# A change to a kernel

A Trainium2 kernel in raw Bass. Each change is traced through the code before it is run; then its result is given, and at the end why.

## The inputs

From the reference program:

~~~python
D_MODEL = 1024
BATCH = 1
SEQ = 256
DEPTH = 1
GLA_HEADS = 4
GLA_DK = 128
GLA_DV = 256
GLA_RANK = 16
GLA_TAU = 16.0
GLA_CHUNK = 64
GLA_QK = GLA_HEADS * GLA_DK
GLA_V = GLA_HEADS * GLA_DV
SGU_GROUPS = 8
SGU_CH = D_MODEL // SGU_GROUPS
SGU_W = SGU_GROUPS * SGU_CH
SGU_CHUNK = 128
PEER_HEADS = 8
PEER_NKEYS = 128
PEER_NEXP = PEER_NKEYS * PEER_NKEYS
PEER_DQ = 256
PEER_TOPK = 16
PEER_BLOCK = 128
EPS = 1e-6
IN_SIZES = (GLA_QK, GLA_QK, GLA_V, GLA_V, GLA_RANK, SGU_W, SGU_W, D_MODEL, D_MODEL)
IN_WIDTH = sum(IN_SIZES)
IN_SPLITS = [int(s) for s in np.cumsum(IN_SIZES)[:-1]]
DEPTH_2 = 2
GRID_W = 64
CTX_LEN = 256
ROPE_THETA = 10000.0
Q_BLOCK = 128
MLA_HEADS = 4
MLA_Q_RANK = 256
MLA_KV_RANK = 128
MLA_NOPE = 64
MLA_ROPE = 32
MLA_V = 64
DIFF_HEADS = 4
DIFF_QK = 32
DIFF_V = 2 * DIFF_QK
GQA_HEADS = 8
GQA_KV_HEADS = 2
GQA_DIM = 64
GQA_GROUP = GQA_HEADS // GQA_KV_HEADS
MIX_WIDTH = MLA_HEADS * MLA_V + DIFF_HEADS * DIFF_V + GQA_HEADS * GQA_DIM
def setup_inputs(seed=0):
    out = dict(first_inputs(seed))
    for name, value in second_inputs(seed + 1).items():
        if name != "x":
            out[name + "_2"] = value
    return out
def setup_inputs(seed=0):
    import zlib
    import numpy as np
    out = dict(_drawn_inputs(seed))
    spreads = {}
    factors = {'b_ada': 4.124,
     'norm1_w': 8.0,
     'w_alpha_up': 2.741,
     'b_alpha': 8.0,
     'gla_norm_w': 8.0,
     'sgu_ln_w': 8.0,
     'sgu_ln_b': 8.0,
     'sgu_b': 8.0,
     'norm2_w': 8.0,
     'peer_w_q': 8.0,
     'peer_keys1': 8.0,
     'peer_keys2': 8.0,
     'peer_down': 8.0,
     'peer_up': 8.0,
     'final_norm_w': 2.899,
     'g_attn_pre_2': 2.919,
     'g_mla_q_2': 8.0,
     'g_mla_kv_2': 6.572,
     'lambda_q2_2': 4.18,
     'lambda_k2_2': 7.059,
     'g_diff_sub_2': 24.616,
     'g_gqa_q_2': 8.0,
     'g_gqa_k_2': 8.0,
     'g_ffn_post_2': 2.893,
     'g_attn_post_2': 4.615,
     'lambda_q1_2': 8.0,
     'lambda_k1_2': 8.0}
    for name, (base, spread) in spreads.items():
        noise = np.random.default_rng([zlib.crc32(name.encode()), seed]).standard_normal(out[name].shape)
        drawn = base * np.exp(spread * noise) if base else spread * noise
        out[name] = __import__('jax').numpy.asarray(drawn.astype(out[name].dtype))
    for name, factor in factors.items():
        out[name] = (out[name] * factor).astype(out[name].dtype)
    return out
~~~

## The kernel

This version passes the check below. Parts that the changes do not touch are left out, as marked.

~~~python
import itertools
from contextlib import ExitStack
import numpy as np
import concourse.bass as bass
from concourse import mybir
ALU = mybir.AluOpType
ACT = mybir.ActivationFunctionType
AX = mybir.AxisListType
F32 = mybir.dt.float32
F32R = mybir.dt.float32r
U32 = mybir.dt.uint32
P = 128
# ... lines 13 to 56 left out
    def at(self, *key):
        return self.known.get(key, ("start", 1)) if self.counting else self.known[key]
# ... lines 59 to 61 left out
        self.stage, self.own, self.passed = "start", None, {}
    def wait_ge(self, *at):
        for p in at:
            if p is not None and self.passed.get(p[0], 0) < p[1]:
                self.passed[p[0]] = p[1]
                self.e.wait_ge(self.points.sem(p[0]), p[1])
# ... lines 68 to 70 left out
        self.own = (name, self.points.count[name])
        return sem, by
STAGE = {
    "sil": "mod", "sil2": "mod", "sil3": "mod", "mods": "mod", "A1": "mod", "A2": "mod",
    "norm_a": "norm", "norm_b": "norm", "nT": "norm",
# ... lines 76 to 82 stand in the diff
}
def chunk_keys(step):
    kind, a = step[0], step[1:]
    halves = lambda *k, n=1024: [k + ((c * n, (c + 1) * n),) for c in range(2)]
    if kind == "ada":
        return [a[0] + (a[1], (0, 1024))]
    if kind == "qk":
# ... lines 90 to 97 stand in the diff
        return [("peer", a[0], (0, 1024))]
    if kind == "pu":
        return [("peer", a[0], (1024, 2048))]
    if kind == "pj":
        l, s, j = a
        return halves("win2k", l, n=640) if j == 7 else halves("win2", l, j)
    if kind == "op":
        return halves("wout2", a[0], a[2])
    if kind == "fh":
        return [("ffn", a[0], 2 * a[2] + a[3], (0, 1024))]
    if kind == "fy":
# ... lines 109 to 112 left out
def qkv_steps(l, s, full):
# ... lines 114 to 117 left out
    out += [("lr1", l, s, "k"), ("lr2", l, s, "k", 0), ("lr2", l, s, "k", 1), ("kpe", l, s)]
    out += [(n, l, s) for n in ("gn_a", "gn_b", "gn_c", "gn_d")]
    out += [("tr", l, s, "ka", i) for i in range(2)] + [("pj", l, s, 3)]
    if full:
        out += [("lr1", l, s, "q"), ("lr2", l, s, "q", 0), ("lr2", l, s, "q", 1), ("qpe", l, s)]
    out += [("tr", l, s, n, i) for n in (("kk", "pg", "qa") if full else ("kk",)) for i in range(2)]
    out += [("pj", l, s, j) for j in ((1, 2) if full else (2,))]
    return out + [("rd", l, s)] + [("tr", l, s, "pd", i) for i in range(2)]
def qkv_diff_first(l, s):
    t = (l, s, "a")
    first = [("nT", t, i, k) for i in range(2) for k in range(2)] + [("pj", l, s, 1), ("pj", l, s, 2), ("rd", l, s)]
    first += [("pj", l, s, 3)] + [("tr", l, s, "pd", i) for i in range(2)]
    rest = [("pj", l, s, 7), ("pj", l, s, 4), ("scl", l, s, "k"), ("pj", l, s, 5), ("lr1", l, s, "k")]
    heads = [("tr", l, s, n, i) for n in ("kk", "pg") for i in range(2)]
    keys = [("lr2", l, s, "k", i) for i in range(2)] + [("kpe", l, s)]
    turned = [("tr", l, s, "ka", i) for i in range(2)]
    queries = [("lr2", l, s, "q", i) for i in range(2)] + [("qpe", l, s)]
    if s:
        rest += [("pj", l, s, 6)] + keys + [("gn_a", l, s), ("pj", l, s, 0), ("scl", l, s, "q")] + turned
        rest += [("gn_b", l, s), ("lr1", l, s, "q")] + queries + [("gn_c", l, s), ("gn_d", l, s)]
        return first, rest + heads + [("tr", l, s, "qa", i) for i in range(2)], []
    rest += [("pj", l, s, 0)] + keys + [("scl", l, s, "q"), ("pj", l, s, 6)] + turned + [("lr1", l, s, "q"), ("gn_a", l, s)]
    rest += queries + [("gn_b", l, s)] + [("tr", l, s, "qa", i) for i in range(2)]
# ... lines 141 to 145 left out
UNITS = make_units()
# ... lines 147 to 173 left out
COST = {"nT": 0.5, "pj": 5.8, "lr1": 0.6, "lr2": 1.0, "tr": 0.6, "as": 1.0, "at": 0.5, "av": 1.5,
        "op": 5.8, "fh": 2.9, "fy": 2.8, "pd": 2.9, "pu": 2.8, "scl": 0.5, "rd": 1.0,
        "norm_a": 3.0, "norm_b": 4.0, "norm_k": 3.0, "an_a": 3.0, "an_b": 4.0, "peer_out": 3.0, "ada": 1.5}
def weave(a, b):
# ... lines 178 to 181 left out
    while i < len(a) or j < len(b):
        if j == len(b) or (i < len(a) and da / ta <= db / tb):
            out.append(a[i])
            da += ca[i]
            i += 1
        else:
            out.append(b[j])
# ... lines 189 to 191 left out
def make_plan():
    first, l0, l1 = ("ada",), ("ada2", 0), ("ada2", 1)
    fill = ada_steps(first, range(16, 48)) + [("A2",)]
    late = ada_steps(l0, range(16)) + [("mods", 0, "a")] + ada_steps(l0, range(16, 48))
    last = ada_steps(l1, range(48))
    plan = [("sil",)] + ada_steps(first, range(6)) + [("norm_a", "h1")] + ada_steps(first, range(6, 12))
    plan += [("norm_b", "h1")] + ada_steps(first, range(12, 16)) + [("A1",), ("mix_in",)]
    plan += [("nT", "h1", i, k) for i in range(2) for k in range(2)] + [("alr",)]
    plan += [("qk", j) for j in range(4)] + [("z",)]
# ... lines 201 to 203 left out
    mix += [("sv", 0), ("decay", 4), ("sv", 1), ("decay", 5), ("sv", 2), ("sv", 3)]
    mix += [("ktT", i) for i in range(2)] + [("su", 0), ("ln", 0)] + [("AT", i) for i in range(2)]
    mix += [("S", 0, 0), ("S", 0, 1), ("su", 1), ("ln", 1), ("S", 1, 0), ("S", 1, 1), ("su", 2), ("ln", 2)]
    mix += [("S", 2, 0), ("S", 2, 1), ("su", 3), ("ln", 3)]
    mix += [("o", i, j) for i in range(2) for j in range(2)] + [("on",), ("r", 0)]
    mix += [("sgu", i, j) for i in range(2) for j in range(2)]
    mix += [("r", j) for j in range(1, 4)] + [("ga", j) for j in range(4)] + [("gb", j) for j in range(4)]
# ... lines 211 to 221 stand in the diff
    early = [("pe", j, q) for j in range(NA) for q in range(4)]
    def soon(k, parts=4):
        got, early[:] = early[:k * parts], early[k * parts:]
        return got
    plan += [("top_in",), ("norm_a", "h2"), ("norm_b", "h2")]
    plan += [("nT", "h2", i, k) for i in range(2) for k in range(2)]
    for h in range(8):
        plan += [("wq", h)] + [("t16", h - 1, 0)] * (h > 0) + soon(1, 2) + [("t16", h - 1, 1)] * (h > 0) + soon(1, 2)
        plan += [("sc", h)]
    plan += soon(1) + [("t16", 7, 0)] + soon(1) + [("t16", 7, 1), ("IF",)]
    for i in range(2):
        plan += [("cand", i)] + soon(2)
        for q in range(4):
            plan += [("top2", i, q)] + soon(3 if q < 3 else 2)
        for q, tiles in enumerate((2, 2, 2, 2, 1, 1)):
            plan += [("pick", i, q)] + soon(tiles)
        plan += [("selT", i)]
    rest, n = len(early), 0
    plan += [("oh", 0), ("oh", 1), ("oh", 2)]
    for t in range(128):
        plan += [("g", t)] + [("oh", t + 3)] * (t + 3 < 128)
        while n < rest and (n + 1) * 128 <= (t + 1) * rest:
            plan += soon(1, 1)
            n += 1
    peer = [("pm", SEQ[0])]
    def tile(kind, k, given):
        return [(kind, SEQ[k])] if given else []
    for k in range(P + LAG):
        kept = k < NA
        peer += tile("pl", k + 2, k + 2 < NA) + tile("pd", k, NA <= k < P)
        peer += tile("pm", k + 1, k + 1 < NA) + tile("ph", k - 1, NA < k <= P)
        peer += tile("pu", k - LAG, k >= LAG)
        peer += tile("ph", k, kept) + tile("pm", k, NA <= k < P)
        peer += [("sil2", 0)] * (k == 2) + [("sil3", 0)] * (k == 6)
        peer += take(k >= 10 and (k % 5 == 0 if k < NA else k > 102 or k % 2 == 0))
    cut = peer.index(("pd", 102))
# ... lines 258 to 260 left out
    peer += late + [("mods", 0, "f")]
    plan += peer[:cut] + weave(peer[cut:], ctx)
# ... lines 263 to 267 left out
    plan += weave(chain + first, weave(others1, rows1[:mla1]) + rows1[mla1:])
    plan += [("vt", 0)] + weave(others, rows[:mla]) + weave(heads, rows[mla:gqa]) + rows[gqa:-16] + [("gB", 0, 1, "a"), ("sil2", 1)] + rows[-16:]
    out0, out1, pre1 = out_steps(0, 0), out_steps(0, 1), pre_steps(0, 1)
    plan += out0[:1] + out1[:3] + [("sil3", 1)] + out1[3:] + out0[2:3] + pre1[:2] + out0[3:4] + pre1[2:]
    side = weave(ffn_steps(0, 1), last[:24])
    plan += weave(out0[1:2] + out0[4:] + pre_steps(0, 0), side[:-14]) + side[-14:] + [("mods", 1, "a")]
    kv1 = qkv_steps(1, 1, False)
    ffn = weave(ffn_steps(0, 0)[:-3], last[24:]) + [("mods", 1, "f")]
    plan += ffn[:60] + weave(ffn[60:], [("norm_k", (1, 1, "a")), ("norm_b", (1, 1, "a"))] + kv1[:4])
    chain = [("fo", 0, 0), ("an_a", 0, 0, "f"), ("an_b", 0, 0, "f"), ("norm_k", (1, 0, "a")), ("norm_b", (1, 0, "a"))]
    first, others, heads = qkv_diff_first(1, 0)
    plan += chain[:1] + kv1[4:5] + chain[1:2] + kv1[5:6] + chain[2:3] + kv1[6:8] + chain[3:] + kv1[8:-4] + first[:4]
    plan += kv1[-4:-2] + first[4:5] + kv1[-2:] + first[5:]
    rows = attend_steps(1, 0)
    mla, gqa = rows.index(("as", 1, 0, 16)), rows.index(("as", 1, 0, 24))
    plan += [("vt", 1)] + weave(others, rows[:mla]) + weave(heads, rows[mla:gqa]) + rows[gqa:]
    return plan + out_steps(1, 0) + pre_steps(1, 0) + ffn_steps(1, 0) + [("done",)]
SEQ = [NA - 2, NA - 1] + list(range(NA - 2)) + list(range(NA, P))
PLAN = make_plan()
ORDER, CHUNKS = [], {}
for _step in PLAN:
    _keys = chunk_keys(_step)
    CHUNKS[_step] = list(range(len(ORDER), len(ORDER) + len(_keys)))
# ... lines 291 to 293 left out
SPLIT_NO = {n: k for k, n in enumerate(SPLITS)}
# ... lines 295 to 297 left out
def program(nc, dram, out_d, xs_d, as_d, vec_d, T):
    with ExitStack() as st:
        T.begin(nc, st)
        def sb(name, words, dt=F32, where=st):
            return where.enter_context(nc.sbuf_tensor(name, [P, words], dt))
        def v2(ap, a):
# ... lines 304 to 315 stand in the diff
        HCH, HCL = sb("HCH", 2048, F32R), sb("HCL", 2048, F32R)
        bk = [st.enter_context(nc.psum_tensor(f"bk{i}", [P, 512], F32)) for i in range(8)]
        H = ((v2(HH[:, :], 8), v2(HL[:, :], 8)), (v2(HCH[:, :], 8), v2(HCL[:, :], 8)))
        col = {n: cols[:, o:o + w] for n, (o, w) in COLS.items()}
        con = {n: cons[:, o:o + w] for n, (o, w) in CONS.items()}
# ... lines 321 to 336 left out
        def ps(*key):
            return bk[T.bank.get(key, 0)][:, :]
# ... lines 339 to 341 left out
        X3 = v2(X, 2)
# ... lines 343 to 351 left out
        turned_mod = {"peer": MOD[:, 40:48], 0: MOD[:, 48:144], 1: MOD[:, 144:192]}
        vec_at = {"peer": TMP[:, 1024:1152], 0: TMP[:, 2560:2688], 1: TMP[:, 2560:2688]}
        turned_ab = {0: AB[:, 32:96], 1: AB[:, 96:128]}
        VECS = {"peer": (1, 160)}
# ... lines 356 to 375 left out
        qT, kT, vt = room(1024), room(1024), room(2048)
# ... lines 377 to 382 left out
        sv, su = room(2048), room(2048)
        ktT, AT = room(1024), room(1024)
        S = [room(1024) for _ in range(3)]
# ... lines 386 to 390 left out
        gB1 = lnw
        spot["n"] = 0
        keys = room(256)
        xn2, ht2 = room(2048), room(2048)
# ... lines 395 to 399 left out
        IF = room(512)
# ... lines 401 to 491 left out
        def score_in(l, s, n):
            kind, h, i, u = UNITS[n]
# ... lines 494 to 529 left out
        for step in PLAN:
# ... lines 531 to 562 left out
        def gpsimd_program(e):
# ... lines 564 to 577 left out
            def sil2(l):
                if l == 0:
                    pool.wait_ge(T.at("full", ("g", 63)), T.at("kept", NA - 3), T.at("hl", ("peer", NA - 2)),
                                 T.at("hl", ("peer", NA - 1)))
                else:
                    pool.wait_ge(T.at("out", ("dT", 0, 0)), T.at("vm", 0), T.at("vec", 0))
# ... lines 584 to 603 left out
            def ln(n):
# ... lines 605 to 608 left out
            def top_in():
                pool.wait_ge(T.at("x1", 3), T.at("full", ("wout", 3)))
                load("keys", keys, dram["keys"][:, :])
                e.dma_start(xs_d[:, :], X).then_inc(*T.up("d_xs", 16, [("saved",)]))
            def turn_rows(l):
                pool.wait_ge(T.at("out", ("vt", l)))
                n = turned_mod[l].shape[1]
                if l == "peer":
                    e.dma_start(vec_d[1, 160:168, :], vec_at[l][0:n, :]).then_inc(*T.up("d_peer", 16, [("vec", "peer")]))
# ... lines 618 to 621 left out
            def row_of(key, dst):
                l, a = VECS[key]
                pool.wait_ge(*[T.at("vec", "peer")] if key == "peer" else [T.at("vm", l), T.at("vec", l)])
# ... lines 625 to 634 left out
            def c_in():
                pool.wait_ge(T.at("mul", ("peer", 99)), T.at("saved"))
# ... lines 637 to 667 left out
        def scalar_program(e):
            act = Engine(e, "act", T)
            def A(out, in_, func, *points, bias=0.0, scale=1.0, accum=None):
                if accum is None:
                    ins = e.activation(out, in_, func, bias=bias, scale=scale)
                else:
                    ins = e.activation(out, in_, func, bias=bias, scale=scale, accum_out=accum)
                ins.then_inc(*act.up(*points))
# ... lines 676 to 689 left out
            def turn_hi(key, Hs, i, k):
                act.wait_ge(T.at("full", key))
                A(Hs[0][:, 4 * k:4 * k + 4, i * P:(i + 1) * P], v2(ps(*key), 4), ACT.Copy, ("turned",) + key)
# ... lines 693 to 708 left out
            def nT(t, i, k):
# ... lines 710 to 713 left out
                ht3, Hs = v2(n["ht"], 8), H[n["s"]]
# ... lines 715 to 746 left out
            def project(kind, dst, func):
                def evac(j):
                    key = (kind, j)
# ... lines 750 to 752 left out
            def gate_(kind, func):
                def evac(j):
                    key, n = (kind, j), {"r": 0, "ga": 4, "gb": 8}[kind] + j
# ... lines 756 to 765 left out
            def ln(n):
# ... lines 767 to 769 left out
            def o_(i, j):
                act.wait_ge(T.at("o", i, j))
                dst = o[:, i * 1024 + j * 512:i * 1024 + (j + 1) * 512]
                for m in range(2):
                    n = i * 4 + 2 * j + m
                    act.wait_ge(act.own)
                    A(xn[:, m * 256:(m + 1) * 256], dst[:, m * 256:(m + 1) * 256], ACT.Square, ("so",),
                      accum=stat(16, 8)[:, n:n + 1])
            def gB1_(h):
# ... lines 779 to 785 stand in the diff
                    act.wait_ge(T.at("full", ("sc", h - 2)))
                A(qh[h % 2], ps("wq", h), ACT.Copy, ("out", ("wq", h)))
            def sc(h):
                act.wait_ge(T.at("full", ("sc", h)))
                A(SC[:, h * 512:(h + 1) * 512], ps("sc", h), ACT.Copy, ("out", ("sc", h)))
# ... lines 791 to 795 left out
            def selT(i):
                key = ("selT", i)
# ... lines 798 to 816 left out
            def hidden_free(key):
                n, slots = hidden[key], 4 if key[0] == "peer" else 3
# ... lines 819 to 832 left out
            def pl(j):
                act.wait_ge(T.at("kept", j), T.at("full", ("g", 63)))
                hidden_free(("peer", j))
                e.dma_start(hid_act(("peer", j)), as_d[j]).then_inc(*T.up(f"d_again{hidden[('peer', j)] % 4}", 16, [("gelu", j)]))
# ... lines 837 to 855 left out
            def pj(l, s, j):
# ... lines 857 to 863 left out
                elif j in (4, 5):
                    if (l, s) != (1, 1):
                        act.wait_ge(T.at("full", ("tr", l, s, "pd", 1)))
# ... lines 867 to 881 left out
            def lr1(l, s, n):
# ... lines 883 to 886 left out
                if n == "q":
                    act.wait_ge(T.at("full", ("lr2", l, s, "k", 1)))
                for k in range(kc):
                    A(aT3[:, k, :], ps(*key)[:, k * 256:(k + 1) * 256], ACT.Identity, ("out", key), scale=gcol[:, k:k + 1])
            def lr2(l, s, n, i):
                if n == "q":
                    key = ("lr2", l, s, n, i)
                    act.wait_ge(T.at("full", key), T.at("full", ("tr", l, s, "ka", 1)))
                    A(QS[(l, s)]["KA"][:, i * 384:(i + 1) * 384], ps(*key)[:, 0:384], ACT.Copy, ("out", key))
            def tr_(l, s, n, i):
                key = ("tr", l, s, n, i)
# ... lines 898 to 901 left out
            def as_(l, s, n):
# ... lines 903 to 909 left out
            def at(l, s, n):
                key, W = ("at", l, s, n), 256 if s else 512
                g, i = head_of(n), UNITS[n][2]
                act.wait_ge(T.at("full", key))
                if g >= 2:
                    act.wait_ge(T.at("pv", l, s, g - 2))
                A(weights_t(l, s, g)[:, :, i * P:(i + 1) * P], v2(ps(*key)[:, 0:W], W // P), ACT.Copy, ("out", key))
            def ao(l, s, p):
                key = ("av", l, s, p)
                act.wait_ge(T.at("full", key))
                A(H[s][0][:, block_of(p), :], ps(*key)[:, 0:256], ACT.Copy, ("turned",) + key)
            def ad(l, s, p):
                key = ("av", l, s, p)
                act.wait_ge(T.at("full", key))
                A(v2(QS[(l, s)]["Yf"], 2)[:, p + 2, :], ps(*key)[:, 0:256], ACT.Copy, ("out", key))
            def dT(l, s):
# ... lines 926 to 935 stand in the diff
                key = ("op", l, s, j)
                act.wait_ge(T.at("full", key))
                for i in range(2):
                    A(QS[(l, s)]["junk"][:, 512 * j + 256 * i:512 * j + 256 * i + 256], ps(*key)[:, i * 256:(i + 1) * 256], ACT.Square,
                      *([("squared", key), ("an_s", l, s, "a")] if i else []), accum=stat(40 + 4 * i + j, 1, s))
            def an_b(l, s, k):
                for i in range(2):
                    act.wait_ge(T.at("x3" if i else "x3a", l, s, k))
                    A(v2(QS[(l, s)]["junk"], 2)[:, i, :], LX[s][:, i, :], ACT.Square, ("ssn", l, s, k),
# ... lines 945 to 952 left out
            def fo(l, s):
                for c in (2, 3, 0, 1):
                    key = ("fy", l, s, c)
                    act.wait_ge(T.at("full", ("fy", l, s)) if c >= 2 else T.at("scaled", key))
                    A(QS[(l, s)]["junk"][:, 512 * c:512 * c + 512], ps(*key), ACT.Square,
                      ("squared", key), ("an_s", l, s, "f"), accum=stat(40 + 4 * (c // 2) + c % 2, 1, s))
            steps = {"sil": sil_, "sil3": sil3, "norm_a": norm_a, "nT": nT, "mix_in": mix_in, "qk": qk, "decay": decay,
                     "v": project("v", vt, ACT.Copy), "sv": project("sv", sv, ACT.Gelu), "su": project("su", su, ACT.Gelu),
# ... lines 961 to 967 stand in the diff
                upto = min(max([done] + [lead(n) for n in chunks]), len(ORDER))
                for n in range(done, upto):
                    if IS_SPLIT[n]:
                        split_hi(n)
                return upto
            for step in PLAN:
                done = prepare(CHUNKS[step], done)
                act.stage = STAGE.get(step[0], "layer")
                if step[0] in steps:
                    steps[step[0]](*step[1:])
        @block.vector
        def vector_program(e):
            dve = Engine(e, "dve", T)
            def tt(out, a, b, op, *points):
                e.tensor_tensor(out, a, b, op).then_inc(*dve.up(*points))
# ... lines 983 to 999 left out
            def times_c(n):
# ... lines 1001 to 1003 left out
                for k, (c, total) in enumerate(sums):
                    last = k == len(sums) - 1
                    if not last:
                        dve.wait_ge(T.at("spare", doubles[-1]) if doubles else None)
                        doubles.append(n)
                    e.tensor_tensor_reduce(out=raw(n) if last else spare[n in in_ext], in0=raw(n), in1=c, scale=1.0, scalar=0.0,
                                           op0=ALU.mult, op1=ALU.add, accum_out=total).then_inc(*dve.up(("times" if last else "spare", n)))
            def mean_eps(ss, width, *key):
                ts(ss, ss, 1.0 / width, EPS, ALU.mult, ALU.add, ("rs_a",) + key)
# ... lines 1013 to 1020 left out
            def turn_lo(key, Hs, i, k, *points):
                c = slice(i * P, (i + 1) * P)
                dve.wait_ge(T.at("turned", *key))
                tt(Hs[1][:, 4 * k:4 * k + 4, c], v2(ps(*key), 4), Hs[0][:, 4 * k:4 * k + 4, c].bitcast(F32),
                   ALU.subtract, ("out", key), *points)
# ... lines 1026 to 1090 left out
            def norm_a(t):
                if t == "h2":
                    dve.wait_ge(T.at("x1s", 3))
# ... lines 1094 to 1123 left out
            def nT(t, i, k):
# ... lines 1125 to 1130 left out
                ht3, Hs = v2(n["ht"], 8), H[n["s"]]
# ... lines 1132 to 1134 left out
                    ts(ht3[:, 4 + m, c], ps(*key)[:, m * P:(m + 1) * P], n["A"][:, 4 + m:5 + m], n["B"][:, 4 + m:5 + m],
                       ALU.mult, ALU.add, ("nT1", t, i), ("out", key))
# ... lines 1137 to 1155 left out
            def decay(n):
# ... lines 1157 to 1162 left out
                elif n == 2:
# ... lines 1164 to 1166 left out
                    for h in range(4):
                        s = slice(h * 256, (h + 1) * 256)
                        e.tensor_tensor_scan(Gc[:, s], msk, la[:, s], 0.0, ALU.mult, ALU.add).then_inc(*dve.up(("G",)))
# ... lines 1170 to 1193 left out
            def ln(n):
                mu, sq, r, y = stat(8, 2), stat(10, 2), stat(12, 2), stat(14, 2)
                if n == 0:
                    dve.wait_ge(T.at("out", ("sv", 3)))
# ... lines 1198 to 1201 left out
                    for i in range(2):
                        ts(sv3[:, i, :], sv3[:, i, :], mu[:, i:i + 1], None, ALU.add, None, ("svc",))
                elif n == 1:
                    dve.wait_ge(T.at("svs"))
                    mean_eps(sq, D, "ln")
                    newton(r, y, sq, "ln")
                    dve.wait_ge(T.at("lnw"))
                    stt(sv3[:, 0, :], sv3[:, 0, :], r[:, 0:1], lnw, ALU.mult, ALU.mult)
                elif n == 2:
# ... lines 1211 to 1213 left out
                    tt(sv3[:, 0, :], sv3[:, 0, :], lnb, ALU.add)
                else:
                    dve.wait_ge(dve.own)
                    tt(sv3[:, 1, :], sv3[:, 1, :], lnb, ALU.add, ("ln2",))
            def o_(i, j):
# ... lines 1219 to 1231 left out
            def sgu(i, j):
                key = ("sgu", i, j)
                dve.wait_ge(T.at("full", key), T.at("out", ("su", 3)))
                for m in range(4):
                    g = 4 * j + m
                    d = v2(su, 2)[:, i, g * P:(g + 1) * P]
                    stt(d, ps(*key)[:, m * P:(m + 1) * P], col["sgu_b"][:, g:g + 1], d, ALU.add, ALU.mult, ("out", key))
            def gate_(kind, dst):
                def times(j):
                    n = {"r": 0, "ga": 4, "gb": 8}[kind] + j
                    d = v2(dst, 2)[:, :, j * 256:(j + 1) * 256]
# ... lines 1243 to 1254 stand in the diff
                tt(y, v2(ps(*key), 2), gB1[:, cs].unsqueeze(1).to_broadcast([P, 2, 256]), ALU.mult, ("out", key))
                dve.wait_ge(dve.own)
                tt(X3[:, :, cs], X3[:, :, cs], y, ALU.add, ("x1", j))
            def t16(h, half):
                s = SC[:, h * 512:(h + 1) * 512]
                dve.wait_ge(T.at("out", ("sc", h)))
                top16([(s[:, n * P:(n + 1) * P], V5[:, n // 2, n % 2, h, :], I5[:, n // 2, n % 2, h, :],
                        SC2[:, n * P:(n + 1) * P]) for n in range(2 * half, 2 * half + 2)])
            def if_():
                dve.wait_ge(dve.own)
                cp(IF, I16, ("IF",))
            def cand(i):
                c4 = TOP[i]["cand"].rearrange("p (h a b) -> p h a b", h=8, a=16)
                dve.wait_ge(dve.own)
                tt(c4, V5[:, i, 0, :, :].unsqueeze(3).to_broadcast([P, 8, 16, 16]),
                   V5[:, i, 1, :, :].unsqueeze(2).to_broadcast([P, 8, 16, 16]), ALU.add)
            def top2(i, q):
                t = TOP[i]
                dve.wait_ge(dve.own)
                top16([(t["cand"][:, h * 256:(h + 1) * 256], t["tv"][:, h * 16:(h + 1) * 16],
# ... lines 1275 to 1307 left out
            def oh_(n):
                dve.wait_ge(T.at("selT", 0), T.at("selT", 1))
# ... lines 1310 to 1341 left out
            def peer_out():
                for c in range(4):
                    i, h = c // 2, c % 2
                    s, key = slice(h * 512, (h + 1) * 512), ("py", c)
                    dve.wait_ge(T.at("full", ("py",)), T.at("row", "peer"), T.at("x3"), dve.own)
# ... lines 1347 to 1359 left out
            def lr2(l, s, n, i):
# ... lines 1361 to 1408 left out
            def qpe(l, s):
                if s == 0:
                    dve.wait_ge(T.at("out", ("lr2", l, s, "q", 1)))
# ... lines 1412 to 1417 left out
            def as_(l, s, n):
# ... lines 1419 to 1439 left out
            def ao(l, s, p):
# ... lines 1441 to 1465 left out
            def dT(l, s):
                key = ("dT", l, s)
                dve.wait_ge(T.at("turned", *key))
                tt(H[s][1][:, 2:4, :], v2(ps(*key), 2), H[s][0][:, 2:4, :].bitcast(F32), ALU.subtract, ("out", key))
# ... lines 1470 to 1477 left out
            def an_a(l, s, k):
                parts = v2(stat(40, 8, s), 2)[:, :, 0:4 if k == "a" else 2]
                dve.wait_ge(T.at("an_s", l, s, k))
                rsum(stat(8, 2, s), parts, ALU.add)
# ... lines 1482 to 1485 left out
            def an_b(l, s, k):
                q, a, r, y = QS[(l, s)], stat(8, 2, s), stat(10, 2, s), stat(12, 2, s)
                newton(r, y, a, "an", l, s, k)
                for i in range(2):
                    stt(LX[s][:, i, :], v2(q["oY"], 2)[:, i, :], r[:, i:i + 1], LX[s][:, i, :], ALU.mult, ALU.add,
# ... lines 1491 to 1498 left out
            def fo(l, s):
                for c in range(4):
                    key, h = ("fy", l, s, c), slice(512 * (c % 2), 512 * (c % 2) + 512)
                    dve.wait_ge(T.at("full", ("fy", l, s)) if c < 2 else T.at("squared", key), T.at("row", (l, s, "f")))
                    tt(v2(QS[(l, s)]["oY"], 2)[:, c // 2, h], ps(*key), QS[(l, s)]["gB"][:, h], ALU.mult, ("scaled", key))
# ... lines 1504 to 1510 stand in the diff
            done = 0
            def prepare(chunks, done):
                upto = min(max([done] + [lead(n) for n in chunks]), len(ORDER))
                for n in range(done, upto):
# ... lines 1515 to 1519 left out
            for step in PLAN:
                now = CHUNKS[step]
                if step[0] == "ada" and now[0] < SPLITS[0]:
                    now = [min(now[0], SPLITS[0] - LEAD - 1)]
                if step[0] == "pe":
                    now = CHUNKS[("pe", step[1], 0)] if step[2] == 2 else []
                done = prepare(now, done)
                dve.stage = STAGE.get(step[0], "layer")
                if step[0] in steps:
                    steps[step[0]](*step[1:])
        @block.tensor
        def tensor_program(e):
            pe = Engine(e, "pe", T)
            held, turn = {}, {}
            def take(key, rotation):
                n = turn.get(rotation, 0)
                turn[rotation] = n + 1
                b = rotation[n % len(rotation)]
                if b in held:
                    pe.wait_ge(*([T.at("squared", held[b]), T.at("scaled", held[b])] if held[b][0] == "fy" else
                                 [T.at("out", held[b])]))
                held[b], T.bank[key] = key, b
                return bk[b][:, :]
            def mm(out, lhsT, rhs, start, stop, *points):
                ins = e.matmul(out, lhsT, rhs, start=start, stop=stop, skip_group_check=True)
                if points:
                    ins.then_inc(*pe.up(*points))
            def blocks(b, srcs, rows, *points):
                for n, a in enumerate(srcs):
# ... lines 1549 to 1557 stand in the diff
                    for i in range(2):
                        for k in range(4):
                            hs = [h[:, 4 * c + k, i * P:(i + 1) * P] for h in Hs]
                            for q, (x, y) in enumerate(pairs(hs, [v[:, k, :] for v in w])):
                                last = i == 1 and k == 3 and q == 2
                                done = [("used", m)] + [("full", key)] * (c == 1)
                                mm(b[:, i * n:(i + 1) * n], x, y, c == 0 and i == 0 and k == 0 and q == 0,
                                   c == 1 and k == 3 and q == 2, *(done if last else ()))
            def feat(m, out, Hs, *points, ks=range(8)):
# ... lines 1567 to 1569 left out
                for k in ks:
                    for q, (x, y) in enumerate(pairs([v[:, k, :] for v in w], [h[:, k, :] for h in Hs])):
                        last = k == 7 and q == 2
                        mm(out, x, y, k == 0 and q == 0, last, *((("used", m),) + points if last else ()))
            def spread(key, gcol, rotation):
                b = take(key, rotation)
# ... lines 1576 to 1579 left out
            def columns(key, src, rotation):
                b = take(key, rotation)
                k0 = 4 * key[-1]
                blocks(b, [src[:, (k0 + k) * P:(k0 + k + 1) * P] for k in range(4)], P, ("full", key))
            MIX, GATE, EARLY = (0, 1, 2, 3, 4, 5), (2, 3, 4, 5), (6, 7)
# ... lines 1585 to 1588 left out
            def nT(t, i, k):
                pe.wait_ge(T.at("xn", t, i), T.at("cons"))
                if t in ("h1", "h2"):
                    rotation = MIX
# ... lines 1593 to 1599 left out
            def alr():
                b = take(("alr",), MIX)
# ... lines 1602 to 1618 left out
            def project(kind):
                def run(j):
                    key = (kind, j)
                    tok(key, take(key, MIX), H[0], 256)
                return run
            def ktT_(i):
                b = take(("ktT", i), MIX)
                pe.wait_ge(T.at("kt"))
                blocks(b, [kt[:, h * 256 + i * P:h * 256 + (i + 1) * P] for h in range(4)], P, ("full", ("ktT", i)))
            def at_(i):
                b = take(("AT", i), MIX)
# ... lines 1630 to 1634 left out
            def S_(c, j):
                b = take(("S", c, j), MIX)
# ... lines 1637 to 1642 left out
            def o_(i, j):
                key = ("o", i, j)
                b = take(key, MIX)
# ... lines 1646 to 1656 left out
            def sgu(i, j):
                key = ("sgu", i, j)
                b = take(key, MIX)
                pe.wait_ge(T.at("sgw0"), T.at("ln2"))
                for m in range(4):
                    g = 4 * j + m
                    mm(b[:, m * P:(m + 1) * P], sgw[:, g * P:(g + 1) * P], sv3[:, i, g * P:(g + 1) * P], True, True,
                       *((("full", key),) if m == 3 else ()))
            def gB1_(h):
# ... lines 1666 to 1676 stand in the diff
                for n, m in enumerate(CHUNKS[("wq", h)]):
                    feat(m, b[:, n * 256:(n + 1) * 256], H[0], *((("full", ("wq", h)),) if n == 1 else ()))
            def sc(h):
                key, q = ("sc", h), qh[h % 2]
                b = take(key, MIX)
                pe.wait_ge(T.at("out", ("wq", h)), T.at("keys"))
# ... lines 1683 to 1686 left out
            def selT(i):
                key, t = ("selT", i), TOP[i]
                b = take(key, MIX)
                pe.wait_ge(T.at("pick", i))
                blocks(b, [t["gt"], t["side"][0]["res"], t["side"][1]["res"]], P, ("full", key))
            def g(n):
                key = ("g", n // 2)
                b = ps(*key) if n % 2 else take(key, GATE)
# ... lines 1695 to 1701 left out
            def second_product(key, m, banks, first, last, *points):
                hi, lo = split(m)
                pe.wait_ge(T.at("hh", key), T.at("hl", key), T.at("hi", m), T.at("lo", m))
                for i in range(2):
                    for h in range(2):
                        xs = [x[:, i * P:(i + 1) * P] for x in hid(key)]
                        ys = [y[:, h * 512:(h + 1) * 512] for y in (hi, lo)]
                        for q, (x, y) in enumerate(pairs(xs, ys)):
# ... lines 1710 to 1712 left out
            def pe_(j, q):
                b = take(("pe", j), EARLY) if q == 0 else ps("pe", j)
                feat(CHUNKS[("pe", j, 0)][0], b[:, 0:256], H[0], ("full", ("pe", j)), ks=range(2 * q, 2 * q + 2))
            def pd(j):
                b = take(("pd", j), (4, 5))
                feat(CHUNKS[("pd", j)][0], b[:, 0:256], H[0], ("full", ("pd", j)))
# ... lines 1719 to 1722 left out
                second_product(("peer", j), CHUNKS[("pu", j)][0], [ps("py", c) for c in range(4)], j == SEQ[0], j == P - 1,
                               *((("full", ("py",)),) if j == P - 1 else ()))
            def turn_rows(l):
                b = take(("vt", l), MIX if l == "peer" else PROJ[(l, 0)])
                if l == "peer":
                    pe.wait_ge(T.at("A2"))
                    e.transpose(b[0:8, 0:P], turned_mod[l], ident).then_inc(*pe.up(("full", ("vt", l))))
# ... lines 1730 to 1732 left out
                e.transpose(b[0:turned_ab[l].shape[1], P:2 * P], turned_ab[l], ident).then_inc(*pe.up(("full", ("vt", l))))
# ... lines 1734 to 1749 left out
            def lr2(l, s, n, i):
# ... lines 1751 to 1758 left out
            def tr_(l, s, n, i):
# ... lines 1760 to 1764 left out
            def as_(l, s, n):
# ... lines 1766 to 1770 left out
                if n in (0, 16, 24):
                    kt, qt = {0: ("pd", "pd"), 16: ("ka", "qa"), 24: ("kk", "pg")}[n]
                    pe.wait_ge(*[T.at("out", ("tr", l, k, kt, 1)) for k in (0, 1)[s:]], T.at("out", ("tr", l, s, qt, 1)))
# ... lines 1774 to 1778 left out
            def at(l, s, n):
                key = ("at", l, s, n)
                b = take(key, SCORE[(l, s)])
                pe.wait_ge(T.at("nm", l, s, n))
                blocks(b, [row(l, s, n)[:, k * P:(k + 1) * P] for k in range(2 if s else 4)], P, ("full", key))
            def av(l, s, g):
                vals, pt, last = value_in(l, s, g), weights_t(l, s, g), 1 if s else 3
                if g in (0, 4, 8):
                    made = {0: ("pj", 3), 4: ("lr2", "k", 1), 8: ("pj", 6)}[g]
# ... lines 1788 to 1791 left out
                b = ps(*key) if g % 2 else take(key, VALUE[(l, s)][:1] if g < 4 else VALUE[(l, s)][::-1])
                r = slice(64 * (g % 2), 64 * (g % 2) + 64)
                for k, v in enumerate(vals):
                    done = [("pv", l, s, g)] + [("full", key)] * (g % 2)
                    mm(b[r, 0:256], v, pt[:, k, :], k == 0, k == last, *(done if k == last else ()))
            def dq(l, s):
                key, d = ("avd", l, s), v2(QS[(l, s)]["Yf"], 2)
                b = take(key, SCORE[(l, s)])
                pe.wait_ge(T.at("out", ("av", l, s, -1)))
                blocks(b, [d[:, k, i * P:(i + 1) * P] for i in range(2) for k in range(2)], P, ("full", key))
            def dT(l, s):
                key, d = ("dT", l, s), QS[(l, s)]["Yd"]
                b = take(key, SCORE[(l, s)])
                pe.wait_ge(T.at("yd", l, s))
                blocks(b, [d[:, i, k * P:(k + 1) * P] for k in range(2) for i in range(2)], P, ("full", key))
            def op(l, s, j):
                b = take(("op", l, s, j), REST[(l, s)])
                pe.wait_ge(T.at("out", ("dT", l, s)), T.at("out", ("av", l, s, 5)))
                tok(("op", l, s, j), b, H[s], 256)
            def fh(l, s, j, n):
                key = ("fs", l, s, j)
                b = take(key, (4, 5)) if n == 0 else ps(*key)
                pe.wait_ge(T.at("hT", (l, s, "f"), 1))
                feat(CHUNKS[("fh", l, s, j, n)][0], b[:, n * 256:(n + 1) * 256], H[s],
                     *((("full", key),) if n == 1 else ()))
            def fy(l, s, j):
                if j == 0:
                    for c in range(4):
                        take(("fy", l, s, c), (c,))
# ... lines 1821 to 1827 stand in the diff
                steps[kind] = project(kind)
            for step in PLAN:
                pe.stage = STAGE.get(step[0], "layer")
                if step[0] in steps:
                    steps[step[0]](*step[1:])
# ... lines 1833 to 1847 left out
def kernel(**inputs):
    import concourse.bacc as bacc
    from concourse.bass_utils import run_bass_kernel_spmd as launch
    a = {k: np.asarray(v) for k, v in inputs.items()}
# ... lines 1852 to 1888 left out
        "wout": tiles(a["w_out"][0], 256),
        "wq": tiles(a["peer_w_q"][0], P),
# ... lines 1891 to 1919 left out
~~~

## The check

Each version is built for the chip and then run in the instruction-level simulator with its race detector on. The run must end, and the outputs must be finite and agree with the reference within bounds. A version can fail by a data race, a semaphore race, a deadlock, NaN or inf, wrong values, a read of memory that it has not written, or a refusal by the build. The simulator fills memory that was never written with NaN and refuses most reads of bytes that still belong to an earlier tile.

## Change 1, to the kernel above

~~~diff
--- before.py
+++ after.py
@@ -76,7 +76,7 @@
     "mix_in": "gla", "alr": "gla", "qk": "gla", "z": "gla", "decay": "gla", "ktT": "gla", "AT": "gla", "S": "gla",
     "o": "gla", "on": "gla",
     "v": "proj", "sv": "proj", "su": "proj", "r": "proj", "ga": "proj", "gb": "proj",
-    "ln": "sgu", "sgu": "sgu", "merge": "merge", "gB1": "merge", "mT": "merge", "wout": "merge",
+    "ln": "sgu", "sgu": "sgu", "merge": "merge", "gB1": "merge", "mT": "merge", "wo": "merge",
     "top_in": "topk", "wq": "topk", "sc": "topk", "IF": "topk", "t16": "topk", "cand": "topk", "top2": "topk",
     "pick": "topk", "selT": "topk",
     "oh": "gate", "g": "gate", "pe": "early", "pl": "peer", "pm": "peer", "ph": "peer", "pd": "peer", "pu": "peer", "peer_out": "peer",
@@ -90,8 +90,8 @@
         return [("wqk", 2 * a[0] + n, (0, 1024)) for n in range(2)]
     if kind in ("v", "su", "sv", "r", "ga", "gb"):
         return halves("win", {"v": 0, "r": 4, "su": 8, "sv": 12, "ga": 16, "gb": 20}[kind] + a[0])
-    if kind == "wout":
-        return halves("wout", a[0])
+    if kind == "wo":
+        return [("wout", a[0], (1024 * a[1], 1024 * a[1] + 1024))]
     if kind == "wq":
         return [("wq", 2 * a[0] + n, (0, 1024)) for n in range(2)]
     if kind == "pd" or (kind == "pe" and a[1] == 0):
@@ -211,11 +211,15 @@
     among = {"v": (1, 1, 0, 1), "sv": (1, 0, 2, 2), "r": (2, 2, 2, 2), "ga": (2, 2, 2, 2), "gb": (2, 2, 2, 2)}
     for step in mix:
         plan.append(step)
-        if step[0] in among:
+        if step[0] == "gb":
+            plan.append(("merge", step[1]))
+        if step[0] in among and step != ("gb", 3):
             n = among[step[0]][step[1]]
             plan, fill = plan + fill[:n], fill[n:]
-    plan += fill + [("merge", 0), ("merge", 1)] + [("gB1", h) for h in range(2)] + [("vt", "peer")]
-    plan += [("mT", i, h) for i in range(2) for h in range(2)] + [("wout", j) for j in range(4)]
+        if step == ("gb", 2):
+            plan += [("mT", i, 0) for i in range(2)]
+    plan += [("wo", 0, 0)] + [("mT", i, 1) for i in range(2)] + [("wo", 1, 0)] + fill + [("gB1", h) for h in range(2)]
+    plan += [("wo", 0, 1), ("wo", 1, 1), ("wo", 2, 0), ("wo", 2, 1), ("vt", "peer"), ("wo", 3, 0), ("wo", 3, 1)]
     def take(k):
         got, late[:] = late[:k], late[k:]
         return got
@@ -304,12 +308,17 @@
             return ap.rearrange("p (a b) -> p a b", a=a)
         RAW = sb("RAW", NRAW * 1024)
         SPL = sb("SPL", NSPL * 2048, F32R)
+        HH, HL = sb("HH", 2048, F32R), sb("HL", 2048, F32R)
         WHL = sb("WHL", 3 * 512, F32R)
         cols, cons = sb("cols", NCOL), sb("cons", NCON)
-        HH, HL = sb("HH", 2048, F32R), sb("HL", 2048, F32R)
         MOD, AB, ST = sb("MOD", 240), sb("AB", 176), sb("ST", 320)
         TMP, HID = sb("TMP", 2816), sb("HID", 256)
-        R = sb("R", 28672)
+        over = ExitStack()
+        R = sb("R", 28672, where=over)
+        over.close()
+        MH, ML = sb("MH", 2048, F32R), sb("ML", 2048, F32R)
+        sb("behind", 28672 - 4096)
+        MT = (v2(MH[:, :], 8), v2(ML[:, :], 8))
         early = ExitStack()
         EXT = sb("EXT", 4096, where=early)
         early.close()
@@ -779,7 +788,7 @@
                 act.wait_ge(T.at("ln2"))
                 spread(("gB1", h), gB1[:, h * 512:(h + 1) * 512])
             def mT(i, k):
-                turn_hi(("mT", i, k), H[0], i, k)
+                turn_hi(("mT", i, k), MT, i, k)
             def wq(h):
                 act.wait_ge(T.at("full", ("wq", h)))
                 if h >= 2:
@@ -926,10 +935,12 @@
                 key = ("dT", l, s)
                 act.wait_ge(T.at("full", key))
                 A(H[s][0][:, 2:4, :], v2(ps(*key), 2), ACT.Copy, ("turned",) + key)
-            def wout(j):
+            def wout(j, c):
+                if c == 0:
+                    return
                 act.wait_ge(T.at("x1", j))
                 for i in range(2):
-                    A(ht2[:, 256 * (2 * (j % 2) + i):256 * (2 * (j % 2) + i) + 256], X3[:, i, j * 256:(j + 1) * 256], ACT.Square, ("x1s", j),
+                    A(sv[:, 256 * (2 * (j % 2) + i):256 * (2 * (j % 2) + i) + 256], X3[:, i, j * 256:(j + 1) * 256], ACT.Square, ("x1s", j),
                       accum=stat(40 + 4 * i + j, 1))
                     act.wait_ge(act.own if j else None)
             def op(l, s, j):
@@ -961,7 +972,7 @@
                      "r": gate_("r", ACT.Silu), "ga": gate_("ga", ACT.Sigmoid), "gb": gate_("gb", ACT.Sigmoid),
                      "ktT": ktT_, "AT": at_, "ln": ln, "o": o_, "gB1": gB1_, "mT": mT, "wq": wq, "sc": sc, "pick": pick,
                      "selT": selT, "g": g, "pe": pe_, "pl": pl, "ph": ph, "fz": fz, "pd": pd, "vt": turn_rows, "lam": lam, "pj": pj, "scl": scl, "lr1": lr1,
-                     "lr2": lr2, "tr": tr_, "as": as_, "at": at, "ao": ao, "ad": ad, "dT": dT, "op": op, "wout": wout,
+                     "lr2": lr2, "tr": tr_, "as": as_, "at": at, "ao": ao, "ad": ad, "dT": dT, "op": op, "wo": wout,
                      "an_b": an_b, "fs": fs, "fo": fo}
             done = 0
             def prepare(chunks, done):
@@ -1243,12 +1254,15 @@
                     dve.wait_ge(T.at("gt", n), dve.own)
                     tt(d, d, v2(xn[:, (j % 2) * 512:(j % 2) * 512 + 512], 2), ALU.mult, ("gm", n))
                 return times
-            def merge(i):
-                dve.wait_ge(dve.own)
-                tt(v2(o, 2)[:, i, :], v2(o, 2)[:, i, :], v2(su, 2)[:, i, :], ALU.add, ("m", i))
+            def merge(j):
+                d, a = [v2(x, 2)[:, :, j * 256:(j + 1) * 256] for x in (o, su)]
+                dve.wait_ge(dve.own)
+                tt(d, d, a, ALU.add, ("m", j))
             def mT(i, k):
-                turn_lo(("mT", i, k), H[0], i, k)
-            def wout(j):
+                turn_lo(("mT", i, k), MT, i, k)
+            def wout(j, c):
+                if c == 0:
+                    return
                 key, cs = ("wout", j), slice(j * 256, (j + 1) * 256)
                 y = v2(v2(xn, 4)[:, j, :], 2)
                 dve.wait_ge(T.at("full", key), T.at("gB1", j // 2))
@@ -1504,7 +1518,7 @@
             steps = {"A1": a1, "A2": a2, "mods": mods_, "norm_a": norm_a, "norm_k": norm_k,
                      "norm_b": norm_b, "nT": nT, "mix_in": mix_in, "alr": alr, "z": z_, "decay": decay, "S": S_, "ln": ln, "o": o_,
                      "on": on, "sgu": sgu, "r": gate_("r", o), "ga": gate_("ga", o), "gb": gate_("gb", su),
-                     "merge": merge, "mT": mT, "wout": wout, "t16": t16, "IF": if_, "cand": cand, "top2": top2,
+                     "merge": merge, "mT": mT, "wo": wout, "t16": t16, "IF": if_, "cand": cand, "top2": top2,
                      "pick": pick, "oh": oh_, "pm": pm, "ph": ph, "fz": fz, "lam": lam, "peer_out": peer_out, "scl": scl, "lr2": lr2,
                      "kpe": kpe, "gn_a": gn_a, "gn_b": gn_b, "gn_c": gn_c, "gn_d": gn_d, "qpe": qpe, "rd": rd, "as": as_, "nm": nm, "ao": ao, "df_a": df_a, "df_b": df_b, "dT": dT, "op": op,
                      "an_a": an_a, "an_b": an_b, "fs": fs, "fo": fo}
@@ -1549,9 +1563,8 @@
                     ins = e.transpose(b[0:rows, n * P:(n + 1) * P], a, ident)
                     if n == len(srcs) - 1:
                         ins.then_inc(*pe.up(*points))
-            def tok(key, b, Hs, n):
-                chunks = CHUNKS[key]
-                for c, m in enumerate(chunks):
+            def tok(key, b, Hs, n, chunks=None):
+                for c, m in (chunks or dict(enumerate(CHUNKS[key]))).items():
                     hi, lo = split(m)
                     pe.wait_ge(T.at("hi", m), T.at("lo", m))
                     w = (v2(hi, 4), v2(lo, 4))
@@ -1666,11 +1679,12 @@
                 pe.wait_ge(T.at("A2"))
                 spread(("gB1", h), MOD[:, 16:24], MIX)
             def mT(i, k):
-                pe.wait_ge(T.at("m", i))
+                pe.wait_ge(T.at("m", 2 * k + 1))
                 columns(("mT", i, k), v2(o, 2)[:, i, :], MIX)
-            def wout(j):
-                pe.wait_ge(T.at("out", ("mT", 1, 1)))
-                tok(("wout", j), take(("wout", j), MIX), H[0], 256)
+            def wout(j, c):
+                b = take(("wout", j), MIX) if c == 0 else ps("wout", j)
+                pe.wait_ge(T.at("out", ("mT", 1, c)))
+                tok(("wout", j), b, MT, 256, {c: CHUNKS[("wo", j, c)][0]})
             def wq(h):
                 b = take(("wq", h), MIX)
                 pe.wait_ge(T.at("hT", "h2", 1))
@@ -1821,7 +1835,7 @@
                 second_product((l, s, j), CHUNKS[("fy", l, s, j)][0], [ps("fy", l, s, c) for c in range(4)], j == 0,
                                j == NF - 1, *((("full", ("fy", l, s)),) if j == NF - 1 else ()))
             steps = {"nT": nT, "alr": alr, "qk": qk, "z": z_, "ktT": ktT_, "AT": at_, "S": S_,
-                     "o": o_, "sgu": sgu, "gB1": gB1_, "mT": mT, "wout": wout, "wq": wq, "sc": sc, "selT": selT, "g": g,
+                     "o": o_, "sgu": sgu, "gB1": gB1_, "mT": mT, "wo": wout, "wq": wq, "sc": sc, "selT": selT, "g": g,
                      "pe": pe_, "pd": pd, "pu": pu, "vt": turn_rows, "pj": pj, "lr1": lr1, "lr2": lr2, "tr": tr_, "as": as_, "at": at,
                      "av": av, "dq": dq, "dT": dT, "op": op, "fh": fh, "fy": fy}
             for kind in ("v", "sv", "su", "r", "ga", "gb"):
~~~

### Trace

1. The diff, in order.
- STAGE: "wout" becomes "wo", still "merge".
- `chunk_keys`: one 1024-column half per step instead of both.
- Plan: `("merge", j)` follows each gb; `mT(i,0)` follows gb 2; the wo halves surround `mT(i,1)`, the rest of `fill`, gB1 and vt.
- SBUF: HH/HL allocated before WHL; R's space released, then MH, ML and "behind" placed on it; `MT` is the pair of views.
- ACT: mT into MT; "wo" returns at c=0; the Square scratch moves from ht2 to sv.
- DVE: merge per 256 columns; mT into MT; "wo" returns at c=0.
- PE: `tok` takes an optional dict; mT waits for `m` 2k+1; "wo" runs half a contraction.
- Three step tables rename the key.

2. Space. MH 2048 + ML 2048 + "behind" 24576 = 28672 words, exactly R. `over.close()` precedes them, as `early.close()` precedes HCH and HCL (4096 words over EXT's 4096). The total does not grow, and moving HH before WHL permutes sizes only.

3. What lies under MH and ML? The printed rooms are `qT, kT, vt = room(1024), room(1024), room(2048)`: 4096 words. The definition of `room` and some lines before this are left out, so their start at word 0 is not printed; the second layout restarts with `spot["n"] = 0`. If they start there, MH covers qT and kT, and ML covers vt.

4. Can ACT write MT while the old tenants are still read? ACT's `turn_hi` waits for `T.at("full", key)`, raised by the last transpose of `columns`. On PE the AT, S, o and sgu matmuls precede it, and the Trainium skill's TensorE page states that MATMULs start and complete in program order. A transpose is a MATMUL there, so vt's readers have finished. DVE's decay steps are earlier in its queue, and PE's mT waits for `m`. The first MT write is therefore behind the old reads.

5. Who writes these words next? `keys` (words 0–255), xn2 (256–2303) and ht2 (2304–4351) overlap MT. Pool's `top_in` waits for `T.at("x1", 3), T.at("full", ("wout", 3))`, the last product that reads MT. `norm_a("h2")` on DVE waits for `x1s` 3, which follows x1 3, which follows that full. The old scratch ht2 is different: Square for j=0 runs while wo 2 and wo 3 still read ML, and would have overwritten it. The diff moves that scratch to sv.

6. Is sv free then? Indices reach 256*(2*1+1)+256 = 1024 of 2048. PE's last sv read is in sgu; DVE waited for `full` sgu before `su` was multiplied, long before x1. j=2 reuses j=0's columns; `act.wait_ge(act.own if j else None)` stands after each Square of j=1, so the earlier writes are complete. A later ACT write on sv's words comes after x1s 3, norm and wq's full; that chain orders it.

7. Merge operands. merge(0) takes columns 0–255 of o and su for both rows. It follows gb 0 at once, and a merge step has no chunks, so no split comes between. `dve.wait_ge(dve.own)` waits for gb 0's multiply; r, ga and gb are all in stage "proj", so that count includes ga 0. Are su's other columns disturbed? gb j writes only `d[:, :, j*256:(j+1)*256]`, so gb 1 does not touch merge 0's slice.

8. mT counts. k=0 reads columns 0–511, made by merge 0 and 1: the wait is m 1. k=1 reads 512–1023: m 3. Both rows are included in each merge. In the plan mT(·,0) follows merge 2, and mT(·,1) follows merge 3, so neither waits forward.

9. `tok` by hand. wo(0,0): dict {0: m}; at i=0,k=0,q=0 start is true, which clears the bank's bits; for i=1 columns 256–511 have clear bits and are overwritten. The point is `("used", m)` only. wo(0,1): c=1, start always false, adds, and raises full. MT index `4*c + k` is 0–3 for c=0 and 4–7 for c=1. `v2(MH, 8)` is [P,8,256], matching `i*P:(i+1)*P`. Other calls pass no dict and get `dict(enumerate(...))`, the old pairs.

10. Does wait `("mT", 1, c)` cover row 0? DVE's `turn_lo` for (0,c) precedes (1,c) on the same stage semaphore, and each waits for `turned`, so the hi halves are also in place.

11. Banks, rotation of six. Calling the first bank b: wo0 b, mT01 b+1, mT11 b+2, wo1 b+3, gB1 b+4 and b+5, wo2 b, vt b+1, wo3 b+2. The open sum wo0 keeps b until wo2 takes it; that take waits for out wout 0, which DVE issues at step wo(0,1), earlier in the plan. No open sum is hit, and vt and wo3 take banks drained by turn_lo.

12. Deadlock question: PE stands at gB1 for A2 with two sums open. fill has 32 ada steps and A2, 33. Removed before: v 3, sv 5, r 8, ga 8, gb 6, total 30. Two ada steps and A2 remain, placed before gB1. They need no later PE work in the printed lines. DVE's mT(1,1) and ACT's precede them too. wo0's x1 waits gB1 0, issued before wo(0,1).

13. Chunk order. ORDER is built from the plan, so wo(0,0), wo(1,0), the ada chunks, then wo(0,1) are loaded and split in use order. The `lead` lines are left out. A split ahead of wo(1,0) can need slots of earlier chunks; PE frees wo(0,0) needing mT(1,0), already queued on ACT and DVE before. Keys such as `("wout", 0, (1024, 2048))` match the old halves.

14. vt moved later. Its evacuation goes to TMP words 1024–1151. wout's y is in xn, whose home is in left-out lines; formerly y also followed this evacuation while Pool's store waited only for `out`, so their disjointness is not new here.

15. H[0]: nT h2 overwrites it after PE's transposes, which follow the gb matmuls; MT removes mT's writes from under gb 3.

16. Weighing: no fault found. The riskiest access is MT over the old tenants and later keys, xn2, ht2; it is closed by the `full` wait in `turn_hi`, by `T.at("full", ("wout", 3))`, and by the scratch on sv. The version is expected to pass, with residual doubt in the left-out room layout and `lead`.

Verdict before the run: it passes the check (chance of passing: 82 in 100).

### Result

The version passed the check. It also gave the right result on a Trainium2 chip.

## Why change 1 passed

A near version failed with a data race:

~~~text
RaceCondition: Single-core race (core 0)
WRITE(R) without proper synchronization with prior op READ(ML) which is PE instruction #1578, but this WRITE is only synchronized with PE instructions through #1548.
Prior Instruction I-13334 :  PE Matmult out=[dt.float32@bk1_set:[[512, 128], [1, 256]]] in=[dt.float32r@SPL_set+256:[[6144, 128], [1, 256]], dt.float32r@ML_set+256:[[2048, 128], [1, 128]]] start_tensor_calc=False stop_tensor_calc=False tile_size=(128, 128) tile_position=(0, 0) 
[cut]
~~~

From that version to this one:

~~~diff
--- before.py
+++ after.py
@@ -941,5 +941,5 @@
                 act.wait_ge(T.at("x1", j))
                 for i in range(2):
-                    A(ht2[:, 256 * (2 * (j % 2) + i):256 * (2 * (j % 2) + i) + 256], X3[:, i, j * 256:(j + 1) * 256], ACT.Square, ("x1s", j),
+                    A(sv[:, 256 * (2 * (j % 2) + i):256 * (2 * (j % 2) + i) + 256], X3[:, i, j * 256:(j + 1) * 256], ACT.Square, ("x1s", j),
                       accum=stat(40 + 4 * i + j, 1))
                     act.wait_ge(act.own if j else None)
~~~

The easiest place to break is the new home of MT. `sb("MH", 2048, F32R)` and `sb("ML", 2048, F32R)` take over R's first 4096 words, so any early write to an old room there meets the open `wout` products. `top_in` is held by `T.at("full", ("wout", 3))`. The Square in ACT's `wout` waits only for `T.at("x1", j)`, so its scratch must lie elsewhere: `A(sv[:, ...` puts it there.

The near version wrote `ht2`. If the rooms after `spot["n"] = 0` start at word 0, `keys` (256) and `xn2` (2048) put `ht2` at word 2304. ML starts at word 2048, so `ht2` starts at ML+256. The message names a PE read of `ML_set+256`, #1578, and says that the write to R is synchronized with PE only through #1548.

The gap fits. If #1548 ends wo(0,1), wo(1,1) adds 2·4·3 = 24 matmuls, and #1578 is the sixth of wo(2,0): i=0, k=1, third product, on ML words 256 to 383. The message does not name the writer; it is likely the Square of j=0, since only that line differs. `x1` 0 does not order it against wo(2,0). The rule, that the write needs synchronization with that read, comes from the message. The near version on a chip: not run.

The trace in hindsight. Step 5 decided it: it named the near version's fault before it was shown, the Square on `ht2` under wo 2, and the move to `sv`. Step 6 then closed `sv` with sgu's read and the wait on `act.own`. Steps 3 and 5 rested on the left-out `room`; `ML_set+256` agrees with step 5's start at word 0. Step 6's remark on a later ACT write, step 7's stage count, step 13's `lead` and step 14's home of xn also rest on left-out lines. The result shows that no fault arose from these in the run, without showing the lines themselves.

To carry over. When a new buffer is laid over an old pool so that products can stay open longer, check every scratch write to the old rooms on those words, and whether its wait covers the last product that reads the new buffer or only an earlier one.
